# Start of the first FFN: a dedicated first gate GEMM on packed weight-plus-activation pieces, with token statistics taken from the natural-layout input

A Trainium2 kernel in Tile, reviewed for correctness before it was run.

## The reference

~~~python
import jax
import jax.numpy as jnp
from jax import lax
import numpy as np
D_MODEL = 1024
BATCH = 1
SEQ = 256
DEPTH = 1
N_HEADS = 16
HEAD_DIM = D_MODEL // N_HEADS
ATTN_WIDTH = N_HEADS * HEAD_DIM
CONV_CHANNELS = D_MODEL
CONV_WIDTH = 31
MOBA_BLOCK = 256
MOBA_TOPK = 3
Q_CHUNK = 32
D_FF = 2816
EPS = 1e-6
NEG_INF = -1e30
IN_COLS = 2 * CONV_CHANNELS + 3 * ATTN_WIDTH + 2 * D_MODEL
SPLITS = (
    CONV_CHANNELS,
    2 * CONV_CHANNELS,
    2 * CONV_CHANNELS + ATTN_WIDTH,
    2 * CONV_CHANNELS + 2 * ATTN_WIDTH,
    2 * CONV_CHANNELS + 3 * ATTN_WIDTH,
    2 * CONV_CHANNELS + 3 * ATTN_WIDTH + D_MODEL,
)
kernel_name = 'hybrid_conformer_conv_moba_block'
def rms_norm(x, g):
    xf = x.astype(jnp.float32)
    y = xf * lax.rsqrt(jnp.mean(xf * xf, axis=-1, keepdims=True) + EPS)
    return (y * g.astype(jnp.float32)).astype(x.dtype)
def layer_norm(x, g, b):
    xf = x.astype(jnp.float32)
    mu = jnp.mean(xf, axis=-1, keepdims=True)
    var = jnp.mean(jnp.square(xf - mu), axis=-1, keepdims=True)
    y = (xf - mu) * lax.rsqrt(var + EPS)
    return (y * g.astype(jnp.float32) + b.astype(jnp.float32)).astype(x.dtype)
def swiglu(h, w_gate, w_up, w_down):
    return (jax.nn.silu(h @ w_gate) * (h @ w_up)) @ w_down
def causal_depthwise_conv(u, w, b):
    y = lax.conv_general_dilated(
        u, w[:, None, :], window_strides=(1,), padding=[(CONV_WIDTH - 1, 0)],
        dimension_numbers=('NWC', 'WIO', 'NWC'), feature_group_count=u.shape[-1])
    return y + b
def moba_attention(q, k, v):
    b, s, h, d = q.shape
    s_pad = -(-s // MOBA_BLOCK) * MOBA_BLOCK
    nb = s_pad // MOBA_BLOCK
    topk = min(MOBA_TOPK, nb)
    pad = ((0, 0), (0, s_pad - s), (0, 0), (0, 0))
    q, k, v = [jnp.pad(t, pad).transpose(0, 2, 1, 3) for t in (q, k, v)]
    kb = k.reshape(b, h, nb, MOBA_BLOCK, d)
    vb = v.reshape(b, h, nb, MOBA_BLOCK, d)
    k_mean = jnp.mean(kb.astype(jnp.float32), axis=3)
    gate = jnp.einsum('bhsd,bhnd->bhsn', q.astype(jnp.float32), k_mean)
    q_blk = jnp.arange(s_pad) // MOBA_BLOCK
    fully_past = jnp.arange(nb)[None, :] < q_blk[:, None]
    gate = jnp.where(fully_past, gate, -jnp.inf)
    _, sel = lax.top_k(gate, topk)
    sel_valid = sel < q_blk[:, None]
    n_chunks = s_pad // Q_CHUNK
    scale = d ** -0.5
    bi = jnp.arange(b)[:, None, None, None]
    hi = jnp.arange(h)[None, :, None, None]
    def to_chunks(t):
        return jnp.moveaxis(t.reshape(b, h, n_chunks, Q_CHUNK, *t.shape[3:]), 2, 0)
    def step(args):
        c, q_c, sel_c, valid_c = args
        q0 = c * Q_CHUNK
        own = q0 // MOBA_BLOCK
        k_own = lax.dynamic_index_in_dim(kb, own, axis=2, keepdims=False)
        v_own = lax.dynamic_index_in_dim(vb, own, axis=2, keepdims=False)
        q_pos = q0 + jnp.arange(Q_CHUNK)
        k_pos = own * MOBA_BLOCK + jnp.arange(MOBA_BLOCK)
        s_own = jnp.einsum('bhqd,bhkd->bhqk', q_c, k_own).astype(jnp.float32) * scale
        s_own = jnp.where(k_pos[None, :] <= q_pos[:, None], s_own, NEG_INF)
        k_sel = kb[bi, hi, sel_c]
        v_sel = vb[bi, hi, sel_c]
        s_sel = jnp.einsum('bhqd,bhqnkd->bhqnk', q_c, k_sel).astype(jnp.float32) * scale
        s_sel = jnp.where(valid_c[..., None], s_sel, NEG_INF)
        logits = jnp.concatenate([s_own, s_sel.reshape(b, h, Q_CHUNK, topk * MOBA_BLOCK)], axis=-1)
        p = jax.nn.softmax(logits, axis=-1)
        p_own = p[..., :MOBA_BLOCK]
        p_sel = p[..., MOBA_BLOCK:].reshape(b, h, Q_CHUNK, topk, MOBA_BLOCK)
        o = (jnp.einsum('bhqk,bhkd->bhqd', p_own, v_own.astype(jnp.float32))
             + jnp.einsum('bhqnk,bhqnkd->bhqd', p_sel, v_sel.astype(jnp.float32)))
        return o.astype(q_c.dtype)
    out = lax.map(step, (jnp.arange(n_chunks), to_chunks(q), to_chunks(sel), to_chunks(sel_valid)))
    out = out.transpose(1, 0, 3, 2, 4).reshape(b, s_pad, h * d)[:, :s]
    return out
def hybrid_layer(x, ffn1_norm, ffn1_w_gate, ffn1_w_up, ffn1_w_down, mix_norm, w_in,
                 conv_dw, conv_dw_bias, conv_ln_gain, conv_ln_bias, w_conv_proj,
                 q_norm, k_norm, w_attn_proj, w_out,
                 ffn2_norm, ffn2_w_gate, ffn2_w_up, ffn2_w_down):
    b, s, _ = x.shape
    x = x + 0.5 * swiglu(rms_norm(x, ffn1_norm), ffn1_w_gate, ffn1_w_up, ffn1_w_down)
    h = rms_norm(x, mix_norm)
    proj = h @ w_in
    conv_a, conv_b, q, k, v, gate_a, gate_b = jnp.split(proj, SPLITS, axis=-1)
    u = conv_a * jax.nn.sigmoid(conv_b)
    u = causal_depthwise_conv(u, conv_dw, conv_dw_bias)
    u = jax.nn.silu(layer_norm(u, conv_ln_gain, conv_ln_bias))
    y_a = u @ w_conv_proj
    q = rms_norm(q.reshape(b, s, N_HEADS, HEAD_DIM), q_norm)
    k = rms_norm(k.reshape(b, s, N_HEADS, HEAD_DIM), k_norm)
    v = v.reshape(b, s, N_HEADS, HEAD_DIM)
    y_b = moba_attention(q, k, v) @ w_attn_proj
    mixed = jax.nn.sigmoid(gate_a) * y_a + jax.nn.sigmoid(gate_b) * y_b
    x = x + mixed @ w_out
    x = x + 0.5 * swiglu(rms_norm(x, ffn2_norm), ffn2_w_gate, ffn2_w_up, ffn2_w_down)
    return x
def setup_inputs(seed: int = 0) -> dict:
    key = jax.random.key(seed)
    ks = jax.random.split(key, 20)
    L = DEPTH
    f32 = jnp.float32
    def normal(k, shape, fan_in):
        return jax.random.normal(k, shape, f32) * (fan_in ** -0.5)
    def gain(k, n):
        return 1.0 + 0.02 * jax.random.normal(k, (L, n), f32)
    def bias(k, n):
        return 0.02 * jax.random.normal(k, (L, n), f32)
    return {
        'x': jax.random.normal(ks[0], (BATCH, SEQ, D_MODEL), f32),
        'ffn1_norm': gain(ks[1], D_MODEL),
        'ffn1_w_gate': normal(ks[2], (L, D_MODEL, D_FF), D_MODEL),
        'ffn1_w_up': normal(ks[3], (L, D_MODEL, D_FF), D_MODEL),
        'ffn1_w_down': normal(ks[4], (L, D_FF, D_MODEL), D_FF),
        'mix_norm': gain(ks[5], D_MODEL),
        'w_in': normal(ks[6], (L, D_MODEL, IN_COLS), D_MODEL),
        'conv_dw': normal(ks[7], (L, CONV_WIDTH, CONV_CHANNELS), CONV_WIDTH),
        'conv_dw_bias': bias(ks[8], CONV_CHANNELS),
        'conv_ln_gain': gain(ks[9], CONV_CHANNELS),
        'conv_ln_bias': bias(ks[10], CONV_CHANNELS),
        'w_conv_proj': normal(ks[11], (L, CONV_CHANNELS, D_MODEL), CONV_CHANNELS),
        'q_norm': gain(ks[12], HEAD_DIM),
        'k_norm': gain(ks[13], HEAD_DIM),
        'w_attn_proj': normal(ks[14], (L, ATTN_WIDTH, D_MODEL), ATTN_WIDTH),
        'w_out': normal(ks[15], (L, D_MODEL, D_MODEL), D_MODEL),
        'ffn2_norm': gain(ks[16], D_MODEL),
        'ffn2_w_gate': normal(ks[17], (L, D_MODEL, D_FF), D_MODEL),
        'ffn2_w_up': normal(ks[18], (L, D_MODEL, D_FF), D_MODEL),
        'ffn2_w_down': normal(ks[19], (L, D_FF, D_MODEL), D_FF),
    }
def reference(x, ffn1_norm, ffn1_w_gate, ffn1_w_up, ffn1_w_down, mix_norm, w_in,
              conv_dw, conv_dw_bias, conv_ln_gain, conv_ln_bias, w_conv_proj,
              q_norm, k_norm, w_attn_proj, w_out,
              ffn2_norm, ffn2_w_gate, ffn2_w_up, ffn2_w_down):
    for i in range(DEPTH):
        x = hybrid_layer(
            x, ffn1_norm[i], ffn1_w_gate[i], ffn1_w_up[i], ffn1_w_down[i], mix_norm[i], w_in[i],
            conv_dw[i], conv_dw_bias[i], conv_ln_gain[i], conv_ln_bias[i], w_conv_proj[i],
            q_norm[i], k_norm[i], w_attn_proj[i], w_out[i],
            ffn2_norm[i], ffn2_w_gate[i], ffn2_w_up[i], ffn2_w_down[i])
    return x
_drawn_inputs = setup_inputs
def setup_inputs(seed=0):
    import zlib
    import numpy as np
    out = dict(_drawn_inputs(seed))
    spreads = {}
    factors = {'ffn1_norm': 6.046,
     'mix_norm': 6.681,
     'conv_dw_bias': 34.64,
     'conv_ln_gain': 170.547,
     'conv_ln_bias': 174.702,
     'q_norm': 24.936,
     'k_norm': 22.616,
     'ffn2_norm': 28.535}
    for name, (base, spread) in spreads.items():
        noise = np.random.default_rng([zlib.crc32(name.encode()), seed]).standard_normal(out[name].shape)
        drawn = base * np.exp(spread * noise) if base else spread * noise
        out[name] = jnp.asarray(drawn.astype(out[name].dtype))
    for name, factor in factors.items():
        out[name] = (out[name] * factor).astype(out[name].dtype)
    return out
~~~

## The kernel before

This version passed the check below.

~~~python
from contextlib import nullcontext
import numpy as np
import concourse.bacc as bacc
import concourse.bass as bass
import concourse.tile as tile
from concourse import mybir
from concourse.bass_utils import run_bass_kernel_spmd
from concourse.masks import make_causal_mask, make_identity
F32 = mybir.dt.float32
F32R = mybir.dt.float32r
AF = mybir.ActivationFunctionType
ALU = mybir.AluOpType
AX = mybir.AxisListType
P = 128
S = 256
D = 1024
KD = D // P
FF = 2816
KF = FF // P
H = 16
HD = 64
TAPS = 31
EPS = 1e-6
NEG = -1e30
CH = 512
C_GM, C_G2, C_QN, C_KN = 0, 8, 16, 17
C_CB, C_LG, C_LB, C_DW = 18, 26, 34, 42
C_ALL = C_DW + KD * TAPS
KP = 2
RAW_BUFS, HI_BUFS, LO_BUFS = 5, 5, 5
B8_BUFS = 13
SIDE = 1.25, 1.5
PUMP = 3, 3.5, 3, 8
WARM = 8
LATER = 2
class Build:
    def __init__(self, nc, tc, io, pools):
        self.nc, self.tc, self.io = nc, tc, io
        self.const, self.wp, self.b8p, self.tmp, self.ps = pools
        self.bg = []
        self.share = 0.0
        self.credit = 0.0
        self.side = 0.0
        self.anchor = None
        self.later = []
    def big(self, name, dt=F32):
        return self.b8p.tile([P, 2048], dt, tag="b8", name=name)
    def acc(self):
        return self.ps.tile([P, CH], F32, tag="acc", name="acc", bufs=3)
    def tr(self):
        return self.ps.tile([P, CH], F32, tag="tr", name="tr", bufs=3)
    def pump(self, n=1):
        self.credit += n
        with self.tc.issue_after(self.anchor.ins) if self.anchor else nullcontext():
            while self.credit >= 1 and self.bg:
                try:
                    next(self.bg[0])
                    self.credit -= 1
                except StopIteration:
                    self.bg.pop(0)
        if not self.bg:
            self.credit = 0
    def drain(self):
        while self.bg:
            self.pump(1000)
    def flush(self):
        todo, self.later = self.later, []
        for f in todo:
            f()
    def split(self, raw, hi, lo, pool_lo):
        nc = self.nc
        nc.scalar.copy(hi, raw)
        eng = nc.gpsimd if pool_lo else nc.vector
        ins = eng.tensor_tensor(lo, raw, hi.bitcast(F32), ALU.subtract)
        if not pool_lo:
            self.anchor = ins
    def gemm(self, w, c, n, kt, ah, al, pump=0, pool=0.0, first=False, split_k=None,
             side=None, before=None):
        nc = self.nc
        acc = [self.acc(), self.acc()]
        k0 = 0
        npiece = 0
        sizes = list(split_k) if split_k else []
        while sum(sizes) < kt:
            sizes.append(min(KP, kt - sum(sizes)))
        for kp in sizes:
            ahead = before(k0) if before is not None else None
            raw = self.wp.tile([P, KP * CH], F32, tag="raw", name="raw", bufs=RAW_BUFS)
            hi = self.wp.tile([P, KP * CH], F32R, tag="hi", name="hi", bufs=HI_BUFS)
            lo = self.wp.tile([P, KP * CH], F32R, tag="lo", name="lo", bufs=LO_BUFS)
            with self.tc.issue_after(ahead.ins) if ahead else nullcontext():
                self.last_dma = nc.sync.dma_start(
                    raw[:, : kp * n].rearrange("p (k n) -> p k n", n=n), w(c, k0, kp)
                )
            step = 1 if first else 2
            for s in range(0, kp, step):
                e = min(s + step, kp)
                self.share += pool
                pool_lo = self.share >= 1.0
                if pool_lo:
                    self.share -= 1.0
                self.split(
                    raw[:, s * n : e * n], hi[:, s * n : e * n], lo[:, s * n : e * n], pool_lo
                )
            for t in range(2):
                o = acc[t][:, :n]
                for j in range(kp):
                    k = k0 + j
                    wh, wl = hi[:, j * n : (j + 1) * n], lo[:, j * n : (j + 1) * n]
                    st, sp = k == 0, k == kt - 1
                    nc.tensor.matmul(o, ah(k, t), wh, start=st, stop=False)
                    nc.tensor.matmul(o, ah(k, t), wl, start=False, stop=False)
                    nc.tensor.matmul(o, al(k, t), wh, start=False, stop=sp)
            k0 += kp
            npiece += 1
            if npiece == LATER:
                self.flush()
            if side is not None:
                self.side += side[1]
                while self.side >= 1:
                    self.side -= 1
                    next(side[0], None)
            self.pump(pump)
        return acc
    def rsqrt_mean(self, ss, n, width):
        nc = self.nc
        ms = self.tmp.tile([P, width], F32, tag=f"ms{width}", name="ms", bufs=2)
        nc.vector.tensor_scalar(ms, ss, 1.0 / n, EPS, ALU.mult, ALU.add)
        r = self.tmp.tile([P, width], F32, tag=f"rs{width}", name="rs", bufs=4)
        nc.gpsimd.tensor_tensor(r, ms, self.neghalf[:, :width], ALU.pow)
        return r
    def sum_squares(self, x, ss, t, c):
        junk = self.tmp.tile([P, CH], F32, tag="junk", name="junk", bufs=2)
        self.nc.scalar.activation(
            junk, x[:, t * D + c * CH : t * D + (c + 1) * CH], AF.Square,
            accum_out=ss[:, c * 2 + t : c * 2 + t + 1],
        )
    def rms(self, ss):
        s2 = self.tmp.tile([P, 2], F32, tag="ss2", name="ss2", bufs=2)
        self.nc.vector.tensor_tensor(s2, ss[:, 0:2], ss[:, 2:4], ALU.add)
        return self.rsqrt_mean(s2, D, 2)
    def to_T(self, src, hi, lo, k0, gain=None):
        nc = self.nc
        ps = self.tr()
        for j in range(2):
            for t in range(2):
                nc.tensor.transpose(
                    ps[:, j * S + t * P : j * S + (t + 1) * P], src(t, j), self.ident
                )
        return self.split_T(ps, hi, lo, k0, 2, gain)
    def split_T(self, ps, hi, lo, k0, nk, gain):
        nc = self.nc
        if gain is None:
            h = hi[:, k0 * S : (k0 + nk) * S]
            ins = nc.scalar.copy(h, ps[:, : nk * S])
            nc.vector.tensor_tensor(
                lo[:, k0 * S : (k0 + nk) * S], ps[:, : nk * S], h.bitcast(F32), ALU.subtract
            )
            return ins
        for j in range(nk):
            g = self.cst[:, gain + k0 + j : gain + k0 + j + 1]
            h = hi[:, (k0 + j) * S : (k0 + j + 1) * S]
            p = ps[:, j * S : (j + 1) * S]
            nc.scalar.activation(h, p, AF.Copy, scale=g)
            nc.vector.scalar_tensor_tensor(
                lo[:, (k0 + j) * S : (k0 + j + 1) * S], p, g, h.bitcast(F32),
                ALU.mult, ALU.subtract,
            )
    @staticmethod
    def parts(hi, lo):
        def ap(x):
            if isinstance(x, list):
                return lambda k, t: x[k // 8][:, (k % 8) * S + t * P : (k % 8) * S + (t + 1) * P]
            return lambda k, t: x[:, k * S + t * P : k * S + (t + 1) * P]
        return ap(hi), ap(lo)
    def ffn(self, wgu, wd, hT, rstd_of, x, emit, tail=None, before=None, after=None):
        nc = self.nc
        ah, al = self.parts(*hT)
        aTh = [self.big(f"aTh{i}", F32R) for i in range(3)]
        aTl = [self.big(f"aTl{i}", F32R) for i in range(3)]
        c = 0
        widths = [CH] * (FF // CH) + ([FF % CH] if FF % CH else [])
        off = 0
        rstd = None
        for i, n in enumerate(widths):
            last = i == len(widths) - 1
            if not last:
                if before is not None and i == 0:
                    g = self.gemm(
                        wgu, c, n, KD, ah, al, first=True, split_k=(1, 1), before=before
                    )
                else:
                    g = self.gemm(wgu, c, n, KD, ah, al)
                c += 1
                if rstd is None:
                    rstd = rstd_of()
                sg = []
                for t in range(2):
                    s = self.tmp.tile([P, CH], F32, tag="sg", name="sg", bufs=3)
                    nc.scalar.activation(
                        s[:, :n], g[t][:, :n], AF.Silu, scale=rstd[:, t : t + 1]
                    )
                    sg.append(s)
                u = self.gemm(wgu, c, n, KD, ah, al)
                c += 1
                if i == 0 and after is not None:
                    after()
                up = [u[t][:, :n] for t in range(2)]
            else:
                g = self.gemm(wgu, c, 2 * n, KD, ah, al)
                c += 1
                sg = []
                for t in range(2):
                    s = self.tmp.tile([P, CH], F32, tag="sg", name="sg", bufs=3)
                    nc.scalar.activation(
                        s[:, :n], g[t][:, :n], AF.Silu, scale=rstd[:, t : t + 1]
                    )
                    sg.append(s)
                up = [g[t][:, n : 2 * n] for t in range(2)]
            av = []
            for t in range(2):
                a = self.tmp.tile([P, CH], F32, tag="av", name="av", bufs=3)
                nc.vector.scalar_tensor_tensor(
                    a[:, :n], up[t], rstd[:, t : t + 1], sg[t][:, :n], ALU.mult, ALU.mult
                )
                av.append(a)
            def transp(av=av, off=off, n=n):
                for j in range(0, n // P, 2):
                    k = off // P + j
                    self.to_T(
                        lambda t, q: av[t][:, (j + q) * P : (j + q + 1) * P],
                        aTh[k // 8], aTl[k // 8], k % 8,
                    )
            self.later.append(transp)
            off += n
        dh, dl = self.parts(aTh, aTl)
        for c in range(D // CH):
            acc = self.gemm(wd, c, CH, KF, dh, dl)
            for t in range(2):
                emit(t, c, acc[t])
            if tail:
                tail(c)
    def residual_T(self, x_new, ss, hi, lo, gain):
        def transp(c):
            for j in (0, 2):
                self.to_T(
                    lambda t, q: x_new[:, t * D + c * CH + (j + q) * P : t * D + c * CH + (j + q + 1) * P],
                    hi, lo, c * 4 + j, gain,
                )
            for t in range(2):
                self.sum_squares(x_new, ss, t, c)
        def tail(c):
            self.later.append(lambda: transp(c))
        return tail
    def conv(self, uT, tiles):
        nc = self.nc
        cst = self.cst
        for c0 in tiles:
            accs = [self.ps.tile([P, S], F32, tag="cv", name="cv", bufs=2) for _ in range(2)]
            for j in range(TAPS - 1, -1, -1):
                sh = TAPS - 1 - j
                for q in range(2):
                    c = c0 + q
                    w = cst[:, C_DW + c * TAPS + j : C_DW + c * TAPS + j + 1]
                    o = accs[q][:, sh:]
                    i = uT[c][:, : S - sh]
                    if sh == 0:
                        nc.vector.tensor_scalar(
                            o, i, w, cst[:, C_CB + c : C_CB + c + 1], ALU.mult, ALU.add
                        )
                    else:
                        nc.vector.scalar_tensor_tensor(o, i, w, o, ALU.mult, ALU.add)
                yield 1
            for q in range(2):
                nc.scalar.copy(uT[c0 + q], accs[q])
    def conv_norm(self, yT, ynat):
        nc = self.nc
        for t in range(2):
            for c0 in range(0, KD, 4):
                ps = self.tr()
                for q in range(4):
                    nc.tensor.transpose(
                        ps[:, q * P : (q + 1) * P], yT[c0 + q][:, t * P : (t + 1) * P], self.ident
                    )
                nc.scalar.copy(ynat[:, t * D + c0 * P : t * D + (c0 + 4) * P], ps)
                yield 1
            st = self.tmp.tile([P, 2, 6], F32, tag="bst", name="bst", bufs=2)
            for c in range(2):
                nc.vector.bn_stats(st[:, c, :], ynat[:, t * D + c * CH : t * D + (c + 1) * CH])
            mv = self.tmp.tile([P, 2], F32, tag="mv", name="mv", bufs=2)
            nc.vector.bn_aggr(mv, st)
            r = self.rsqrt_mean(mv[:, 1:2], 1, 1)
            yield 1
            for c in range(2):
                y = ynat[:, t * D + c * CH : t * D + (c + 1) * CH]
                nc.vector.tensor_scalar(y, y, mv[:, 0:1], r, ALU.subtract, ALU.mult)
            yield 1
    def conv_act(self, ynat, hi, lo, after):
        nc = self.nc
        cst = self.cst
        for c in range(0, KD, 2):
            ps = self.tr()
            for q in range(2):
                for t in range(2):
                    nc.tensor.transpose(
                        ps[:, q * S + t * P : q * S + (t + 1) * P],
                        ynat[:, t * D + (c + q) * P : t * D + (c + q + 1) * P], self.ident,
                    )
            z = self.tmp.tile([P, CH], F32, tag="junk", name="z", bufs=2)
            with self.tc.issue_after(after.ins):
                for q in range(2):
                    nc.scalar.activation(
                        z[:, q * S : (q + 1) * S], ps[:, q * S : (q + 1) * S], AF.Silu,
                        bias=cst[:, C_LB + c + q : C_LB + c + q + 1],
                        scale=cst[:, C_LG + c + q : C_LG + c + q + 1],
                    )
            h = hi[:, c * S : (c + 2) * S]
            nc.scalar.copy(h, z)
            nc.vector.tensor_tensor(lo[:, c * S : (c + 2) * S], z, h.bitcast(F32), ALU.subtract)
    def head_norm(self, acc, rstd, c, dst, gain):
        nc = self.nc
        xs = []
        for t in range(2):
            r1 = rstd[:, t : t + 1]
            x = self.tmp.tile([P, CH], F32, tag="sg", name="hx", bufs=3)
            nc.scalar.activation(x, acc[t], AF.Copy, scale=r1)
            sq = self.tmp.tile([P, CH], F32, tag="junk", name="hsq", bufs=2)
            nc.scalar.activation(sq, acc[t], AF.Square, scale=r1)
            ss = self.tmp.tile([P, 8], F32, tag="hss", name="hss", bufs=2)
            nc.vector.tensor_reduce(
                ss, sq.rearrange("p (h d) -> p h d", d=HD), AX.X, ALU.add
            )
            r = self.rsqrt_mean(ss, HD, 8)
            xn = self.tmp.tile([P, CH], F32, tag="av", name="hxn", bufs=3)
            nc.vector.tensor_tensor(
                xn.rearrange("p (h d) -> p h d", d=HD),
                x.rearrange("p (h d) -> p h d", d=HD),
                r.unsqueeze(2).to_broadcast((P, 8, HD)), ALU.mult,
            )
            xs.append(xn)
        def transp():
            for j in (0, 2):
                ps = self.tr()
                for q in range(2):
                    for t in range(2):
                        nc.tensor.transpose(
                            ps[:, q * S + t * P : q * S + (t + 1) * P],
                            xs[t][:, (j + q) * P : (j + q + 1) * P], self.ident,
                        )
                k = c * 4 + j
                nc.scalar.activation(
                    dst[:, k * S : (k + 2) * S], ps, AF.Copy, scale=self.cst[:, gain : gain + 1]
                )
        self.later.append(transp)
    def attention(self, qT, kT, v, oh, ol):
        nc = self.nc
        scale = HD ** -0.5
        sums = {}
        probs = {}
        def score(h):
            b, r = h // 2, slice((h % 2) * HD, (h % 2 + 1) * HD)
            sums[h] = self.tmp.tile([P, 2], F32, tag="sums", name="sums", bufs=3)
            ps = self.tr()
            for t in range(2):
                nc.tensor.matmul(
                    ps[:, t * P : t * P + (t + 1) * P],
                    qT[r, b * S + t * P : b * S + (t + 1) * P],
                    kT[r, b * S : b * S + (t + 1) * P],
                    start=True, stop=True,
                )
            pr = self.tmp.tile([P, 3 * P], F32, tag="pr", name="pr", bufs=3)
            mx = self.tmp.tile([P, 2], F32, tag="mx", name="mx", bufs=3)
            nb = self.tmp.tile([P, 2], F32, tag="nb", name="nb", bufs=3)
            for t in range(2):
                sl = slice(t * P, t * P + (t + 1) * P)
                nc.vector.tensor_tensor_reduce(
                    pr[:, sl], ps[:, sl], self.mask[:, (1 - t) * P :], 1.0, NEG,
                    ALU.add, ALU.max, mx[:, t : t + 1],
                )
            self.anchor = nc.vector.tensor_scalar(nb, mx, -scale, None, ALU.mult)
            for t in range(2):
                sl = slice(t * P, t * P + (t + 1) * P)
                nc.scalar.activation(
                    pr[:, sl], pr[:, sl], AF.Exp, bias=nb[:, t : t + 1], scale=scale,
                    accum_out=sums[h][:, t : t + 1],
                )
            probs[h] = pr
        def value(h):
            pr = probs.pop(h)
            g = h // 4
            ps = self.tr()
            for i in range(3):
                nc.tensor.transpose(
                    ps[:, i * P : (i + 1) * P], pr[:, i * P : (i + 1) * P], self.ident
                )
            pT = self.tmp.tile([P, 3 * P], F32, tag="pT", name="pT", bufs=2)
            nc.scalar.copy(pT, ps[:, : 3 * P])
            if h % 4 == 0:
                self.on = self.tmp.tile([P, CH], F32, tag="on", name="on", bufs=2)
            on = self.on
            for t in range(2):
                o = ps[:, 3 * P + t * HD : 3 * P + (t + 1) * HD]
                for kt in range(t + 1):
                    nc.tensor.matmul(
                        o, pT[:, (t + kt) * P : (t + kt + 1) * P],
                        v[:, kt * D + h * HD : kt * D + (h + 1) * HD],
                        start=kt == 0, stop=kt == t,
                    )
            rs = self.tmp.tile([P, 2], F32, tag="rsum", name="rsum", bufs=2)
            nc.vector.reciprocal(rs, sums.pop(h))
            nc.vector.tensor_tensor(
                on.rearrange("p (t h d) -> p t h d", t=2, d=HD)[:, :, h % 4, :],
                ps[:, 3 * P :].rearrange("p (t d) -> p t d", d=HD),
                rs.unsqueeze(2).to_broadcast((P, 2, HD)), ALU.mult,
            )
            if h % 4 == 3:
                self.last_att = self.to_T(
                    lambda t, q: on[:, t * S + q * P : t * S + (q + 1) * P], oh, ol, g * 2
                )
        for h in range(H + 1):
            if h < H:
                score(h)
                yield 1
            if h > 0:
                value(h - 1)
                yield 1
    def run(self):
        nc, tc, io = self.nc, self.tc, self.io
        cst = self.cst = self.const.tile([P, C_ALL], F32, name="cst")
        x = self.big("x")
        xT = self.big("xT")
        hTh, hTl = self.big("hTh", F32R), self.big("hTl", F32R)
        def w_of(name, kt, n_of=lambda c: CH, off_of=None):
            t = io[name]
            def f(c, k0, kp):
                n = n_of(c)
                base = c * P * kt * CH
                a = t[base : base + P * kt * n].rearrange("(p k n) -> p k n", p=P, n=n)
                return a[:, k0 : k0 + kp, :]
            return f
        warm = self.const.tile([P, 1], F32, name="warm")
        nc.vector.memset(warm, 0.0)
        nc.scalar.activation(warm, warm, AF.Silu)
        idle = self.const.tile([P, P], F32, name="idle")
        nc.vector.memset(idle, 0.0)
        wps = self.tr()
        for _ in range(WARM):
            nc.tensor.matmul(wps[:, :P], idle, idle, start=True, stop=True)
        xT_d = io["xT"]
        sq = self.big("sq")
        self.ones = self.const.tile([P, 2], F32, name="ones")
        nc.vector.memset(self.ones, 1.0)
        def start(k0):
            if k0 == 0:
                dma = nc.sync.dma_start(x0, io["x0"])
                ks = (0,)
            elif k0 == 1:
                dma = nc.sync.dma_start(xT[:, S : 2 * S], xT_d[:, S : 2 * S])
                ks = (1,)
            else:
                sl = slice(k0 * S, (k0 + 2) * S)
                dma = nc.sync.dma_start(xT[:, sl], xT_d[:, sl])
                ks = (k0, k0 + 1)
            for j in ks:
                g = x0[:, j : j + 1]
                sl = slice(j * S, (j + 1) * S)
                src = xT[:, sl] if j else x0[:, KD:]
                nc.gpsimd.tensor_tensor(sq[:, sl], src, src, ALU.mult)
                if j:
                    nc.gpsimd.tensor_tensor(sq[:, :S], sq[:, :S], sq[:, sl], ALU.add)
                nc.scalar.activation(hTh[:, sl], src, AF.Copy, scale=g)
                nc.vector.scalar_tensor_tensor(
                    hTl[:, sl], src, g, hTh[:, sl].bitcast(F32), ALU.mult, ALU.subtract
                )
            return dma
        x0 = self.const.tile([P, KD + S], F32, name="x0")
        self.neghalf = self.const.tile([P, 8], F32, name="neghalf")
        nc.gpsimd.memset(self.neghalf, -0.5)
        self.ident = self.const.tile([P, P], F32, name="ident")
        make_identity(nc, self.ident)
        self.mask = self.const.tile([P, 2 * P], F32, name="mask")
        nc.gpsimd.memset(self.mask, 0.0)
        make_causal_mask(nc, self.mask[:, P:], mask_val=NEG)
        def ss_tile(name):
            return self.tmp.tile([P, 4], F32, tag="ss", name=name, bufs=2)
        def rstd_x():
            sums = self.tr()
            for t in range(2):
                nc.tensor.matmul(
                    sums[:, t : t + 1], sq[:, t * P : (t + 1) * P], self.ones[:, :1],
                    start=True, stop=True,
                )
            return self.rsqrt_mean(sums[:, :2], D, 2)
        def load_rest():
            with tc.issue_after(self.last_dma.ins):
                nc.sync.dma_start(cst, io["cst"])
                nc.sync.dma_start(
                    x.rearrange("p (t d) -> p t d", t=2),
                    io["x"].rearrange("(t p) d -> p t d", p=P),
                )
        x1 = self.big("x1")
        h1h, h1l = self.big("h1h", F32R), self.big("h1l", F32R)
        ss1 = ss_tile("ss1")
        def emit_into(dst, src):
            def emit(t, c, acc):
                sl = slice(t * D + c * CH, t * D + (c + 1) * CH)
                nc.vector.scalar_tensor_tensor(
                    dst[:, sl], acc, 0.5, src[:, sl], ALU.mult, ALU.add
                )
            return emit
        self.ffn(
            w_of("w1gu", KD), w_of("w1d", KF), (hTh, hTl), rstd_x, x, emit_into(x1, x),
            self.residual_T(x1, ss1, h1h, h1l, C_GM), before=start, after=load_rest,
        )
        w_in = w_of("w_in", KD)
        mh, ml = self.parts(h1h, h1l)
        uT = [self.const.tile([P, S], F32, name=f"uT{c}") for c in range(KD)]
        rstd = None
        ynat = self.big("ynat")
        for c in range(2):
            b = self.gemm(w_in, 2 * c, CH, KD, mh, ml, pump=PUMP[0], pool=0.75)
            if rstd is None:
                rstd = self.rms(ss1)
            sg = []
            for t in range(2):
                s = self.tmp.tile([P, CH], F32, tag="sg", name="sb", bufs=3)
                nc.scalar.activation(s, b[t], AF.Sigmoid, scale=rstd[:, t : t + 1])
                sg.append(s)
            a = self.gemm(w_in, 2 * c + 1, CH, KD, mh, ml, pump=PUMP[0], pool=0.75)
            un = []
            for t in range(2):
                u = self.tmp.tile([P, CH], F32, tag="av", name="un", bufs=3)
                nc.vector.scalar_tensor_tensor(
                    u, a[t], rstd[:, t : t + 1], sg[t], ALU.mult, ALU.mult
                )
                un.append(u)
            def transp(c=c, un=un):
                for j in (0, 2):
                    ps = self.tr()
                    for q in range(2):
                        for t in range(2):
                            nc.tensor.transpose(
                                ps[:, q * S + t * P : q * S + (t + 1) * P],
                                un[t][:, (j + q) * P : (j + q + 1) * P], self.ident,
                            )
                    for q in range(2):
                        nc.scalar.copy(uT[c * 4 + j + q], ps[:, q * S : (q + 1) * S])
                self.bg.append(self.conv(uT, (c * 4, c * 4 + 2)))
            self.later.append(transp)
        self.later.append(lambda: self.bg.append(self.conv_norm(uT, ynat)))
        qT, kT, v = self.big("qT"), self.big("kT"), self.big("v")
        oh, ol = self.big("oh", F32R), self.big("ol", F32R)
        att = self.attention(qT, kT, v, oh, ol)
        cn = 4
        for c in range(2):
            side = (att, SIDE[0]) if c else None
            for dst, gain in ((kT, C_KN), (qT, C_QN)):
                acc = self.gemm(w_in, cn, CH, KD, mh, ml, pump=PUMP[1], pool=0.75, side=side)
                cn += 1
                self.head_norm(acc, rstd, c, dst, gain)
            acc = self.gemm(w_in, cn, CH, KD, mh, ml, pump=PUMP[1], pool=0.75, side=side)
            cn += 1
            for t in range(2):
                nc.scalar.activation(
                    v[:, t * D + c * CH : t * D + (c + 1) * CH], acc[t], AF.Copy,
                    scale=rstd[:, t : t + 1],
                )
        gates = []
        for g in range(2):
            dst = self.big(f"gate{g}")
            gates.append(dst)
            for c in range(2):
                acc = self.gemm(
                    w_in, cn, CH, KD, mh, ml, pump=PUMP[2], pool=0.75, side=(att, SIDE[1])
                )
                cn += 1
                for t in range(2):
                    nc.scalar.activation(
                        dst[:, t * D + c * CH : t * D + (c + 1) * CH], acc[t], AF.Copy,
                        scale=rstd[:, t : t + 1],
                    )
        for _ in att:
            pass
        u2h, u2l = self.big("u2h", F32R), self.big("u2l", F32R)
        gb, ga = gates
        ph, pl = self.parts(oh, ol)
        wb = w_of("w_attn", KD)
        with tc.issue_after(self.last_att.ins):
            for g in (gb, ga):
                for i in range(4):
                    sl = slice(i * CH, (i + 1) * CH)
                    last = nc.scalar.activation(g[:, sl], g[:, sl], AF.Sigmoid)
        for c in range(2):
            acc = self.gemm(wb, c, CH, KD, ph, pl, pump=PUMP[3])
            if c:
                self.drain()
                self.conv_act(ynat, u2h, u2l, last)
            for t in range(2):
                sl = slice(t * D + c * CH, t * D + (c + 1) * CH)
                nc.vector.tensor_tensor(gb[:, sl], acc[t], gb[:, sl], ALU.mult)
        mTh, mTl = self.big("mTh", F32R), self.big("mTl", F32R)
        ph, pl = self.parts(u2h, u2l)
        wa = w_of("w_conv", KD)
        for c in range(2):
            acc = self.gemm(wa, c, CH, KD, ph, pl)
            for t in range(2):
                sl = slice(t * D + c * CH, t * D + (c + 1) * CH)
                nc.vector.tensor_tensor(ga[:, sl], acc[t], ga[:, sl], ALU.mult)
                nc.vector.tensor_tensor(gb[:, sl], ga[:, sl], gb[:, sl], ALU.add)
            def transp(c=c):
                for j in (0, 2):
                    self.to_T(
                        lambda t, q: gb[:, t * D + c * CH + (j + q) * P : t * D + c * CH + (j + q + 1) * P],
                        mTh, mTl, c * 4 + j,
                    )
            self.later.append(transp)
        x2 = self.big("x2")
        h2h, h2l = self.big("h2h", F32R), self.big("h2l", F32R)
        ss2 = ss_tile("ss2t")
        tail = self.residual_T(x2, ss2, h2h, h2l, C_G2)
        ph, pl = self.parts(mTh, mTl)
        wo = w_of("w_out", KD)
        for c in range(2):
            acc = self.gemm(wo, c, CH, KD, ph, pl)
            for t in range(2):
                sl = slice(t * D + c * CH, t * D + (c + 1) * CH)
                nc.vector.tensor_tensor(x2[:, sl], acc[t], x1[:, sl], ALU.add)
            tail(c)
        out = io["out"]
        def emit_out(t, c, acc):
            sl = slice(t * D + c * CH, t * D + (c + 1) * CH)
            o = self.tmp.tile([P, CH], F32, tag="sg", name="ot", bufs=3)
            for i in range(2):
                h = slice(i * S, (i + 1) * S)
                xs = x2[:, t * D + c * CH + i * S : t * D + c * CH + (i + 1) * S]
                nc.vector.scalar_tensor_tensor(o[:, h], acc[:, h], 0.5, xs, ALU.mult, ALU.add)
                nc.sync.dma_start(
                    out[t * P : (t + 1) * P, c * CH + i * S : c * CH + (i + 1) * S], o[:, h]
                )
        self.ffn(
            w_of("w2gu", KD), w_of("w2d", KF), (h2h, h2l), lambda: self.rms(ss2), x2, emit_out
        )
def _pack(cols, kt):
    return np.concatenate(
        [c.reshape(kt, P, c.shape[1]).transpose(1, 0, 2).reshape(-1) for c in cols]
    )
def _chunks(w):
    return [w[:, i : i + CH] for i in range(0, w.shape[1], CH)]
def _gate_up(g, u):
    cols = []
    for i in range(0, FF - FF % CH, CH):
        cols += [g[:, i : i + CH], u[:, i : i + CH]]
    r = FF - FF % CH
    cols.append(np.concatenate([g[:, r:], u[:, r:]], axis=1))
    return _pack(cols, KD)
def kernel(x, ffn1_norm, ffn1_w_gate, ffn1_w_up, ffn1_w_down, mix_norm, w_in,
           conv_dw, conv_dw_bias, conv_ln_gain, conv_ln_bias, w_conv_proj,
           q_norm, k_norm, w_attn_proj, w_out,
           ffn2_norm, ffn2_w_gate, ffn2_w_up, ffn2_w_down):
    x2d = np.asarray(x).reshape(S, D)
    def feat(v):
        return np.asarray(v).reshape(KD, P).T
    def head(v):
        return np.concatenate([np.asarray(v).reshape(HD)] * 2)[:, None]
    dw = np.asarray(conv_dw)[0].reshape(TAPS, KD, P).transpose(2, 1, 0).reshape(P, KD * TAPS)
    cst = np.ascontiguousarray(np.concatenate(
        [feat(mix_norm), feat(ffn2_norm), head(q_norm), head(k_norm),
         feat(conv_dw_bias), feat(conv_ln_gain), feat(conv_ln_bias), dw], axis=1))
    xT = np.ascontiguousarray(x2d.T.reshape(KD, P, S).transpose(1, 0, 2).reshape(P, KD * S))
    wi = np.asarray(w_in)[0]
    sec = [wi[:, i * D : (i + 1) * D] for i in range(7)]
    ca, cb, q, k, v, ga, gb = [_chunks(s) for s in sec]
    order = [cb[0], ca[0], cb[1], ca[1], k[0], q[0], v[0], k[1], q[1], v[1], *gb, *ga]
    data = {
        "x": np.ascontiguousarray(x2d),
        "x0": np.ascontiguousarray(np.concatenate([feat(ffn1_norm), xT[:, :S]], axis=1)),
        "xT": xT,
        "cst": cst,
        "w1gu": _gate_up(np.asarray(ffn1_w_gate)[0], np.asarray(ffn1_w_up)[0]),
        "w1d": _pack(_chunks(np.asarray(ffn1_w_down)[0]), KF),
        "w_in": _pack(order, KD),
        "w_conv": _pack(_chunks(np.asarray(w_conv_proj)[0]), KD),
        "w_attn": _pack(_chunks(np.asarray(w_attn_proj)[0]), KD),
        "w_out": _pack(_chunks(np.asarray(w_out)[0]), KD),
        "w2gu": _gate_up(np.asarray(ffn2_w_gate)[0], np.asarray(ffn2_w_up)[0]),
        "w2d": _pack(_chunks(np.asarray(ffn2_w_down)[0]), KF),
    }
    nc = bacc.Bacc("TRN2", target_bir_lowering=False, num_devices=1)
    io = {n: nc.dram_tensor(n, a.shape, F32, kind="ExternalInput").ap() for n, a in data.items()}
    io["out"] = nc.dram_tensor("out", (S, D), F32, kind="ExternalOutput").ap()
    with tile.TileContext(nc, schedule_with_timeline_sim=True) as tc:
        with (
            tc.tile_pool(name="const", bufs=1) as const,
            tc.tile_pool(name="wp", bufs=1) as wp,
            tc.tile_pool(name="b8p", bufs=B8_BUFS) as b8p,
            tc.tile_pool(name="tmp", bufs=2) as tmp,
            tc.tile_pool(name="ps", bufs=1, space=bass.MemoryType.PSUM) as ps,
        ):
            Build(nc, tc, io, (const, wp, b8p, tmp, ps)).run()
    res = run_bass_kernel_spmd(nc, [data], core_ids=[0])
    return res.results[0]["out"].reshape(1, S, D)
~~~

## The change

The change shortens the kernel's start. The host packs each K slice after slice 0 of the first gate weight next to the matching slice of the transposed input, so one DMA brings both for each of these slices, and a new `gemm_first` scales, splits and multiplies all slices one by one. The row statistics for the first RMS norm now come from ScalarE `Square` activations with `accum_out` over the natural-layout `x`, which is loaded right after the first GEMM's pieces. The resident transposed input, the GpSimd squares and the ones-vector matmul are removed, and `gemm` loses its special cases.

~~~diff
--- before.py
+++ after.py
@@ -73,36 +73,57 @@
         eng = nc.gpsimd if pool_lo else nc.vector
         ins = eng.tensor_tensor(lo, raw, hi.bitcast(F32), ALU.subtract)
         if not pool_lo:
             self.anchor = ins
-    def gemm(self, w, c, n, kt, ah, al, pump=0, pool=0.0, first=False, split_k=None,
-             side=None, before=None):
+    def gemm_first(self, x0, w0, rest, hT):
+        nc = self.nc
+        acc = [self.acc(), self.acc()]
+        hTh, hTl = hT
+        ah, al = self.parts(*hT)
+        for k in range(KD):
+            raw = self.wp.tile([P, KP * CH], F32, tag="raw", name="raw", bufs=RAW_BUFS)
+            hi = self.wp.tile([P, KP * CH], F32R, tag="hi", name="hi", bufs=HI_BUFS)
+            lo = self.wp.tile([P, KP * CH], F32R, tag="lo", name="lo", bufs=LO_BUFS)
+            if k == 0:
+                nc.sync.dma_start(x0, self.io["x0"])
+                nc.sync.dma_start(raw[:, :CH], w0)
+                xk = x0[:, KD:]
+            else:
+                self.last_dma = nc.sync.dma_start(raw[:, : CH + S], rest[:, k - 1, :])
+                xk = raw[:, CH : CH + S]
+            g = x0[:, k : k + 1]
+            sl = slice(k * S, (k + 1) * S)
+            nc.scalar.activation(hTh[:, sl], xk, AF.Copy, scale=g)
+            nc.vector.scalar_tensor_tensor(
+                hTl[:, sl], xk, g, hTh[:, sl].bitcast(F32), ALU.mult, ALU.subtract
+            )
+            self.split(raw[:, :CH], hi[:, :CH], lo[:, :CH], False)
+            for t in range(2):
+                o, st, sp = acc[t], k == 0, k == KD - 1
+                nc.tensor.matmul(o, ah(k, t), hi[:, :CH], start=st, stop=False)
+                nc.tensor.matmul(o, ah(k, t), lo[:, :CH], start=False, stop=False)
+                nc.tensor.matmul(o, al(k, t), hi[:, :CH], start=False, stop=sp)
+        return acc
+    def gemm(self, w, c, n, kt, ah, al, pump=0, pool=0.0, split_k=None, side=None):
         nc = self.nc
         acc = [self.acc(), self.acc()]
         k0 = 0
         npiece = 0
         sizes = list(split_k) if split_k else []
         while sum(sizes) < kt:
             sizes.append(min(KP, kt - sum(sizes)))
         for kp in sizes:
-            ahead = before(k0) if before is not None else None
             raw = self.wp.tile([P, KP * CH], F32, tag="raw", name="raw", bufs=RAW_BUFS)
             hi = self.wp.tile([P, KP * CH], F32R, tag="hi", name="hi", bufs=HI_BUFS)
             lo = self.wp.tile([P, KP * CH], F32R, tag="lo", name="lo", bufs=LO_BUFS)
-            with self.tc.issue_after(ahead.ins) if ahead else nullcontext():
-                self.last_dma = nc.sync.dma_start(
-                    raw[:, : kp * n].rearrange("p (k n) -> p k n", n=n), w(c, k0, kp)
-                )
-            step = 1 if first else 2
-            for s in range(0, kp, step):
-                e = min(s + step, kp)
-                self.share += pool
-                pool_lo = self.share >= 1.0
-                if pool_lo:
-                    self.share -= 1.0
-                self.split(
-                    raw[:, s * n : e * n], hi[:, s * n : e * n], lo[:, s * n : e * n], pool_lo
-                )
+            self.last_dma = nc.sync.dma_start(
+                raw[:, : kp * n].rearrange("p (k n) -> p k n", n=n), w(c, k0, kp)
+            )
+            self.share += pool
+            pool_lo = self.share >= 1.0
+            if pool_lo:
+                self.share -= 1.0
+            self.split(raw[:, : kp * n], hi[:, : kp * n], lo[:, : kp * n], pool_lo)
             for t in range(2):
                 o = acc[t][:, :n]
                 for j in range(kp):
                     k = k0 + j
@@ -172,9 +193,9 @@
             if isinstance(x, list):
                 return lambda k, t: x[k // 8][:, (k % 8) * S + t * P : (k % 8) * S + (t + 1) * P]
             return lambda k, t: x[:, k * S + t * P : k * S + (t + 1) * P]
         return ap(hi), ap(lo)
-    def ffn(self, wgu, wd, hT, rstd_of, x, emit, tail=None, before=None, after=None):
+    def ffn(self, wgu, wd, hT, rstd_of, x, emit, tail=None, first=None):
         nc = self.nc
         ah, al = self.parts(*hT)
         aTh = [self.big(f"aTh{i}", F32R) for i in range(3)]
         aTl = [self.big(f"aTl{i}", F32R) for i in range(3)]
@@ -184,12 +205,10 @@
         rstd = None
         for i, n in enumerate(widths):
             last = i == len(widths) - 1
             if not last:
-                if before is not None and i == 0:
-                    g = self.gemm(
-                        wgu, c, n, KD, ah, al, first=True, split_k=(1, 1), before=before
-                    )
+                if first is not None and i == 0:
+                    g = first()
                 else:
                     g = self.gemm(wgu, c, n, KD, ah, al)
                 c += 1
                 if rstd is None:
@@ -202,10 +221,8 @@
                     )
                     sg.append(s)
                 u = self.gemm(wgu, c, n, KD, ah, al)
                 c += 1
-                if i == 0 and after is not None:
-                    after()
                 up = [u[t][:, :n] for t in range(2)]
             else:
                 g = self.gemm(wgu, c, 2 * n, KD, ah, al)
                 c += 1
@@ -427,16 +444,14 @@
     def run(self):
         nc, tc, io = self.nc, self.tc, self.io
         cst = self.cst = self.const.tile([P, C_ALL], F32, name="cst")
         x = self.big("x")
-        xT = self.big("xT")
         hTh, hTl = self.big("hTh", F32R), self.big("hTl", F32R)
-        def w_of(name, kt, n_of=lambda c: CH, off_of=None):
+        def w_of(name, kt, first=0):
             t = io[name]
             def f(c, k0, kp):
-                n = n_of(c)
-                base = c * P * kt * CH
-                a = t[base : base + P * kt * n].rearrange("(p k n) -> p k n", p=P, n=n)
+                base = (c - first) * P * kt * CH
+                a = t[base : base + P * kt * CH].rearrange("(p k n) -> p k n", p=P, n=CH)
                 return a[:, k0 : k0 + kp, :]
             return f
         warm = self.const.tile([P, 1], F32, name="warm")
         nc.vector.memset(warm, 0.0)
@@ -445,35 +460,8 @@
         nc.vector.memset(idle, 0.0)
         wps = self.tr()
         for _ in range(WARM):
             nc.tensor.matmul(wps[:, :P], idle, idle, start=True, stop=True)
-        xT_d = io["xT"]
-        sq = self.big("sq")
-        self.ones = self.const.tile([P, 2], F32, name="ones")
-        nc.vector.memset(self.ones, 1.0)
-        def start(k0):
-            if k0 == 0:
-                dma = nc.sync.dma_start(x0, io["x0"])
-                ks = (0,)
-            elif k0 == 1:
-                dma = nc.sync.dma_start(xT[:, S : 2 * S], xT_d[:, S : 2 * S])
-                ks = (1,)
-            else:
-                sl = slice(k0 * S, (k0 + 2) * S)
-                dma = nc.sync.dma_start(xT[:, sl], xT_d[:, sl])
-                ks = (k0, k0 + 1)
-            for j in ks:
-                g = x0[:, j : j + 1]
-                sl = slice(j * S, (j + 1) * S)
-                src = xT[:, sl] if j else x0[:, KD:]
-                nc.gpsimd.tensor_tensor(sq[:, sl], src, src, ALU.mult)
-                if j:
-                    nc.gpsimd.tensor_tensor(sq[:, :S], sq[:, :S], sq[:, sl], ALU.add)
-                nc.scalar.activation(hTh[:, sl], src, AF.Copy, scale=g)
-                nc.vector.scalar_tensor_tensor(
-                    hTl[:, sl], src, g, hTh[:, sl].bitcast(F32), ALU.mult, ALU.subtract
-                )
-            return dma
         x0 = self.const.tile([P, KD + S], F32, name="x0")
         self.neghalf = self.const.tile([P, 8], F32, name="neghalf")
         nc.gpsimd.memset(self.neghalf, -0.5)
         self.ident = self.const.tile([P, P], F32, name="ident")
@@ -482,23 +470,26 @@
         nc.gpsimd.memset(self.mask, 0.0)
         make_causal_mask(nc, self.mask[:, P:], mask_val=NEG)
         def ss_tile(name):
             return self.tmp.tile([P, 4], F32, tag="ss", name=name, bufs=2)
-        def rstd_x():
-            sums = self.tr()
-            for t in range(2):
-                nc.tensor.matmul(
-                    sums[:, t : t + 1], sq[:, t * P : (t + 1) * P], self.ones[:, :1],
-                    start=True, stop=True,
-                )
-            return self.rsqrt_mean(sums[:, :2], D, 2)
-        def load_rest():
+        def first():
+            g = self.gemm_first(
+                x0, io["w1f"][: P * CH].rearrange("(p n) -> p n", n=CH),
+                io["w1f"][P * CH :].rearrange("(p k n) -> p k n", p=P, n=CH + S), (hTh, hTl),
+            )
             with tc.issue_after(self.last_dma.ins):
-                nc.sync.dma_start(cst, io["cst"])
                 nc.sync.dma_start(
                     x.rearrange("p (t d) -> p t d", t=2),
                     io["x"].rearrange("(t p) d -> p t d", p=P),
                 )
+            return g
+        ss0 = ss_tile("ss0")
+        def rstd_x():
+            nc.sync.dma_start(cst, io["cst"])
+            for t in range(2):
+                for c in range(2):
+                    self.sum_squares(x, ss0, t, c)
+            return self.rms(ss0)
         x1 = self.big("x1")
         h1h, h1l = self.big("h1h", F32R), self.big("h1l", F32R)
         ss1 = ss_tile("ss1")
         def emit_into(dst, src):
@@ -508,10 +499,10 @@
                     dst[:, sl], acc, 0.5, src[:, sl], ALU.mult, ALU.add
                 )
             return emit
         self.ffn(
-            w_of("w1gu", KD), w_of("w1d", KF), (hTh, hTl), rstd_x, x, emit_into(x1, x),
-            self.residual_T(x1, ss1, h1h, h1l, C_GM), before=start, after=load_rest,
+            w_of("w1gu", KD, first=1), w_of("w1d", KF), (hTh, hTl), rstd_x, x, emit_into(x1, x),
+            self.residual_T(x1, ss1, h1h, h1l, C_GM), first=first,
         )
         w_in = w_of("w_in", KD)
         mh, ml = self.parts(h1h, h1l)
         uT = [self.const.tile([P, S], F32, name=f"uT{c}") for c in range(KD)]
@@ -665,19 +656,22 @@
     dw = np.asarray(conv_dw)[0].reshape(TAPS, KD, P).transpose(2, 1, 0).reshape(P, KD * TAPS)
     cst = np.ascontiguousarray(np.concatenate(
         [feat(mix_norm), feat(ffn2_norm), head(q_norm), head(k_norm),
          feat(conv_dw_bias), feat(conv_ln_gain), feat(conv_ln_bias), dw], axis=1))
-    xT = np.ascontiguousarray(x2d.T.reshape(KD, P, S).transpose(1, 0, 2).reshape(P, KD * S))
+    xT = np.ascontiguousarray(x2d.T.reshape(KD, P, S).transpose(1, 0, 2))
+    gu1 = _gate_up(np.asarray(ffn1_w_gate)[0], np.asarray(ffn1_w_up)[0])
+    w1 = gu1[: P * KD * CH].reshape(P, KD, CH)
+    first = np.concatenate([w1[:, 1:], xT[:, 1:]], axis=2)
     wi = np.asarray(w_in)[0]
     sec = [wi[:, i * D : (i + 1) * D] for i in range(7)]
     ca, cb, q, k, v, ga, gb = [_chunks(s) for s in sec]
     order = [cb[0], ca[0], cb[1], ca[1], k[0], q[0], v[0], k[1], q[1], v[1], *gb, *ga]
     data = {
         "x": np.ascontiguousarray(x2d),
-        "x0": np.ascontiguousarray(np.concatenate([feat(ffn1_norm), xT[:, :S]], axis=1)),
-        "xT": xT,
+        "x0": np.ascontiguousarray(np.concatenate([feat(ffn1_norm), xT[:, 0]], axis=1)),
+        "w1f": np.concatenate([w1[:, 0].reshape(-1), first.reshape(-1)]),
         "cst": cst,
-        "w1gu": _gate_up(np.asarray(ffn1_w_gate)[0], np.asarray(ffn1_w_up)[0]),
+        "w1gu": gu1[P * KD * CH :],
         "w1d": _pack(_chunks(np.asarray(ffn1_w_down)[0]), KF),
         "w_in": _pack(order, KD),
         "w_conv": _pack(_chunks(np.asarray(w_conv_proj)[0]), KD),
         "w_attn": _pack(_chunks(np.asarray(w_attn_proj)[0]), KD),
~~~

## The check

The check is the build for the chip, then a run in the instruction-level simulator with its race detector on. The run must end, and the outputs must be finite and agree with the reference within bounds. The ways it can end:

A. it passes
B. a data race: two accesses to the same memory (SBUF, PSUM or DRAM) that nothing orders, a PSUM bank conflict among them
C. a semaphore race: a wait that different increments can meet, or an increment or clear that is not ordered with a wait and can change what the wait sees
D. deadlock or hang: instructions wait on each other for ever, whether the build finds the cycle, the simulator stops, or the run times out
E. NaN or inf turns up in an output or on the way
F. wrong values: finite, but they differ from the reference by more than the check allows
G. a read of memory that was never written or still holds another tile's data, or an access out of bounds
H. the build refuses the kernel: no space, an operand or instruction that the hardware rules do not allow, or a check of the builder such as low-precision accumulation
I. the chip stops the program with an error

## The review, before the run

**Host packing.** `_pack` lays a chunk out as (P, kt, n), so `gu1[: P * KD * CH].reshape(P, KD, CH)` is gate chunk 0. `first` joins `w1[:, 1:]` and `xT[:, 1:]` on axis 2, giving (128, 7, 768). `w1f` holds 65,536 + 688,128 floats. The kernel views them as `(p n)` with n=CH and `(p k n)` with n=CH+S, so k resolves to 7. `rest[:, k - 1, :]` therefore delivers weight slice k and x slice k together. `x0` is 8 gain columns plus `xT[:, 0]`, 264 wide, matching its tile.

**Chunk offsets.** Gate and up total 5632 columns, which is 11 chunks of 512, and the ragged tail is joined to a full 512. `w1gu` drops chunk 0. The first call through `wgu` has c=1, and `base = (c - first) * P * kt * CH` gives 0, which is up chunk 0. The last has c=10 and base nine chunks, and ten chunks are stored. FFN2 and all other users keep `first=0`. No caller passed `n_of`, so fixing n=CH is sound.

**gemm_first.** DMA shapes match: `raw[:, : CH + S]` is 768 of 1024 columns, and the unwritten columns are never read. All four readers of `raw` are traced after its DMA. `hTh` slice k is written by ScalarE, read by VectorE for `hTl`, and then both are read by matmuls of the same k. Tile sees every access. `raw`, `hi` and `lo` rotate over 5 slots for 8 pieces, and no reader outlives its piece.

**PSUM.** The two accumulators use separate banks. `start` is set only at k=0 on the first of three matmuls, and `stop` at k=7 on the last. Bank count stays 3 + 3 + 2 = 8. Removing the `sums` tile only eases `tr`.

**Statistics.** `sum_squares` reads `x[:, t * D + c * CH : ...]` and writes column `c * 2 + t`. `rms` adds columns 0:2 to 2:4, giving one value per token half. `acc[t]` row p is token t·128+p, the same token as `x` partition p in half t. `ss0` has all four columns written before `rms(ss0)`. This is the path already used for `ss1`.

**Slots.** Tag `ss` now has three tiles on two buffers. `ss2t` needs `ss0`'s slot, whose last reader is the add inside the first `rms`, long finished. `junk` has two buffers and each of these writes has no later reader. `b8` loses `xT` and `sq`. During FFN1 it holds `x`, `hTh`, `hTl` and six `aT` tiles, 9, and then `x1`, `h1h`, `h1l`, at most 12 of 13. SBUF use does not grow.

**Deadlock, the place deserving least trust.** The up GEMM needs a fourth `acc` slot, which waits for `Silu` on g[0]. That waits for `rstd`, hence for the `x` DMA on the sync queue. A cycle would need a later weight DMA, blocked on a `raw` slot, to sit ahead of `x`. The `x` DMA is tied to `self.last_dma`, the k=7 piece, and precedes the up GEMM's DMAs in program order. Its slot is free, so it is ready earlier than any blocked weight load. The eight first pieces recycle `raw`, `hi` and `lo` without needing `rstd`. ScalarE's `sum_squares` wait on that DMA and, from the third on, on a `junk` slot that an earlier one frees. There is no cycle.

**cst.** Its DMA now has no issue edge. Its first reader is `split_T` with a gain in `residual_T`, traced later, so Tile orders the pair.

**Leftovers.** `self.ones`, `xT`, `sq`, `before` and `after` have no remaining users. `nullcontext` is still used in `pump`. `self.last_dma` is set for k ≥ 1 before use. The whole tile `acc[t]` as matmul output is the same 512-column bank that was sliced before.

**Numerics.** The high/low products are unchanged, and the sum of squares stays in fp32.

Chances: A 0.93, B 0.01, C 0.005, D 0.02, E 0.005, F 0.01, G 0.005, H 0.01, I 0.005.

Forecast: A

## The result

The version passed the check. It also gave the right result on a Trainium2 chip.

## Why

The version passed the check and was right on a chip. No earlier try and no run with a part left out is shown, so the reasons below come from the code and its counts.

**Packed slices.** `_pack` orders a chunk as (P, kt, n), so `gu1[: P * KD * CH].reshape(P, KD, CH)` is gate chunk 0. `np.concatenate([w1[:, 1:], xT[:, 1:]], axis=2)` gives (128, 7, 768). The kernel reads `rest[:, k - 1, :]` into `raw[:, : CH + S]`, so weight slice k and activation slice k arrive in one DMA. Writing `k` for `k - 1` would skip slice 1, scale each later slice by its neighbour's gain and step past the seventh slice at the last trip (not run).

**Shifted chunks.** FFN1's `wgu` starts at c=1, because `first()` replaces the call for c=0 while `c += 1` still runs. `base = (c - first) * P * kt * CH` then gives 0 for up chunk 0 and nine chunks for c=10. `gu1[P * KD * CH :]` holds exactly ten chunks. Without `first=1` every later FFN1 gate and up chunk would be read one place late, and c=10 would start at the end of the tensor (not run).

**The load of `x`.** The earlier version loaded `x` in `load_rest`, after the up GEMM. Now `rstd_x` reads `x` between the gate and up GEMMs through `self.sum_squares(x, ss0, t, c)`. The load therefore had to move, and it sits at the end of `first()`, ahead of `rstd_x` in code order. Tile thus records a read after write and makes ScalarE wait for the DMA. Left in its old place, the load would have come after its first reader, and nothing would have made that read wait for it (not run).

**The statistics.** `ss0` gets column `c * 2 + t` from each of four activations, and `rms` adds columns 0:2 to 2:4. That is the full sum for token half t on partition p. Row p of accumulator t is the same token, since `x` is loaded with `"(t p) d -> p t d"`. The gain is not part of the sum, as the reference requires. It enters only through `hTh` and `hTl`.

**Slots in order.** `gemm_first` holds two of three `acc` slots. In code order the `Silu` activations that read them come next, then the up GEMM, whose second accumulator is first written by its t=1 matmuls. That write is the waiter, and the gate accumulator is the holder. Its release is an earlier instruction in code, which needs `rstd`, hence `x`.

The `x` DMA needs no `acc`, `raw`, `hi` or `lo` slot of its own, but `issue_after` puts it behind the k=7 piece, which needs an earlier piece's `raw` slot back. The eight first pieces recycle their slots without `rstd`. The up GEMM has four pieces, fewer than the five slots of each weight tag, so none of them needs a sibling's slot back. The wait can end.

**Partial writes.** Only 768 of 1024 columns of `raw` are filled, or 512 at k=0. Every reader stays inside: `raw[:, CH : CH + S]`, `raw[:, :CH]` and, at k=0, `x0[:, KD:]`.

**PSUM groups.** Each accumulator fills its own bank. `start=st` is true only for the first product at k=0, so no other group clears its bits.

**Not settled.** The order the scheduler chose for the queues is not shown. Neither are the size of the numerical error and whether the start became faster.

## On a chip

A simulator pass alone leaves chip timing open, and the Trainium skill's VectorE page also describes hangs between Vector instructions whose SBUF inputs start in different quadrants; the `scalar_tensor_tensor` in `gemm_first` reads all its SBUF operands from partition 0, so it is not such an instruction. Here the chip run also gave the right result, which the stated result shows, while the speed gain rests on nothing shown.

## The review in hindsight

The forecast was right. The deciding steps were the two counts on the packed weights, seven slices and ten remaining chunks, and the walk from the up GEMM's accumulator through `Silu` and `rstd` to the `x` DMA.

One step was thinner than it looked: "Its slot is free, so it is ready earlier than any blocked weight load." Readiness was used there in place of a count. For the up GEMM's loads a count was in the code too: the up GEMM makes four pieces with `KP = 2`, and the weight tags have five slots each. Its loads need back only slots that the first GEMM frees without `rstd`.

The review also checked the `x` load mainly for deadlock. It did not say outright that `first()` puts the load ahead of its new reader in `rstd_x`, where the removed `after` hook would have put it behind. That is what keeps the new statistics defined.

## What to carry to other kernels

When a value is computed from a different buffer than before, check that the buffer's load now stands ahead of its new first reader in code order. When the first chunk is taken out of a packed tensor, recompute the base of the first and the last remaining chunk and compare with the stored length. When a PSUM release comes to depend on a new DMA, follow the chain from the waiting write to that DMA and count the slots it passes through.
